# Layer 1 (RWKV-7): TensorE instructions placed under manual scheduling for the whole layer

A Trainium2 kernel in Tile, reviewed for correctness before it was run.

## The reference

~~~python
import math
import jax, jax.numpy as jnp
from jax import lax
import numpy as np
D_MODEL = 2048
BATCH = 1
SEQ = 512
DEPTH = 2
N_MIXERS = 2
N_ATTN_LAYERS = (DEPTH + 1) // 2
N_RWKV_LAYERS = DEPTH // 2
N_VRES_LAYERS = max(N_RWKV_LAYERS - 1, 0)
DA_HEAD_DIM = 128
DA_VALUE_DIM = 2 * DA_HEAD_DIM
DA_HEADS = D_MODEL // DA_VALUE_DIM
DA_WIDTH = DA_HEADS * DA_VALUE_DIM
DA_IN_COLS = 4 * DA_WIDTH
ROPE_THETA = 10000.0
Q_BLOCK = 128
RW_HEAD_DIM = 64
RW_HEADS = D_MODEL // RW_HEAD_DIM
RW_WIDTH = RW_HEADS * RW_HEAD_DIM
DECAY_RANK = max(32, int(round(1.8 * D_MODEL ** 0.5 / 32)) * 32)
ICLR_RANK = max(32, int(round(1.8 * D_MODEL ** 0.5 / 32)) * 32)
VRES_RANK = max(32, int(round(1.3 * D_MODEL ** 0.5 / 32)) * 32)
RW_IN_COLS = 4 * RW_WIDTH + DECAY_RANK + ICLR_RANK
RW_SPLITS = [RW_WIDTH, 2 * RW_WIDTH, 3 * RW_WIDTH, 4 * RW_WIDTH, 4 * RW_WIDTH + DECAY_RANK]
GN_EPS = 64e-5
NORM_EPS = 1e-6
kernel_name = "hybrid_diffattn_rwkv7_interleaved"
F32 = jnp.float32
def rms_norm(x, gain, eps=NORM_EPS):
    xf = x.astype(F32)
    y = xf * lax.rsqrt(jnp.mean(xf * xf, axis=-1, keepdims=True) + eps)
    return (y * gain.astype(F32)).astype(x.dtype)
def rope_tables(positions):
    inv = ROPE_THETA ** (-jnp.arange(0, DA_HEAD_DIM, 2, dtype=F32) / DA_HEAD_DIM)
    ang = positions.astype(F32)[..., None] * inv
    ang = jnp.concatenate([ang, ang], axis=-1)
    return jnp.cos(ang)[:, :, None, None, :], jnp.sin(ang)[:, :, None, None, :]
def apply_rope(x, cos, sin):
    xf = x.astype(F32)
    x1, x2 = jnp.split(xf, 2, axis=-1)
    rot = jnp.concatenate([-x2, x1], axis=-1)
    return (xf * cos + rot * sin).astype(x.dtype)
def causal_diff_attention(q, k, v, lam):
    B, T, H, _, dh = q.shape
    dv = v.shape[-1]
    nb = T // Q_BLOCK
    scale = dh ** -0.5
    qb = jnp.moveaxis(q.reshape(B, nb, Q_BLOCK, H, 2, dh), 1, 0)
    key_pos = jnp.arange(T)
    vf = v.astype(F32)
    neg = jnp.finfo(F32).min
    def one_block(args):
        j, qj = args
        s = jnp.einsum('bqhcd,bkhcd->bhcqk', qj, k).astype(F32) * scale
        q_pos = j * Q_BLOCK + jnp.arange(Q_BLOCK)
        mask = key_pos[None, :] <= q_pos[:, None]
        p = jax.nn.softmax(jnp.where(mask, s, neg), axis=-1)
        a = p[:, :, 0] - lam * p[:, :, 1]
        return jnp.einsum('bhqk,bkhd->bqhd', a, vf)
    out = lax.map(one_block, (jnp.arange(nb), qb))
    return jnp.moveaxis(out, 0, 1).reshape(B, T, H, dv)
def diff_attention_mixer(h, cos, sin, w_in, q_gain, k_gain, lam_q1, lam_k1, lam_q2, lam_k2,
                         subln_w, w_out, lambda_init):
    B, T, _ = h.shape
    proj = h @ w_in
    q, k, v, gate = jnp.split(proj, 4, axis=-1)
    q = q.reshape(B, T, DA_HEADS, 2, DA_HEAD_DIM)
    k = k.reshape(B, T, DA_HEADS, 2, DA_HEAD_DIM)
    v = v.reshape(B, T, DA_HEADS, DA_VALUE_DIM)
    q = apply_rope(rms_norm(q, q_gain), cos, sin)
    k = apply_rope(rms_norm(k, k_gain), cos, sin)
    lam = (jnp.exp(jnp.sum(lam_q1.astype(F32) * lam_k1.astype(F32)))
           - jnp.exp(jnp.sum(lam_q2.astype(F32) * lam_k2.astype(F32))) + lambda_init)
    o = causal_diff_attention(q, k, v, lam)
    o = rms_norm(o, subln_w) * (1.0 - lambda_init)
    o = o.reshape(B, T, DA_WIDTH).astype(h.dtype) * jax.nn.silu(gate)
    return o @ w_out
def token_shift(p):
    return jnp.pad(p, ((0, 0), (1, 0), (0, 0)))[:, :-1]
def wkv7_scan(r, w, k, v, a, b):
    B, T, H, N = r.shape
    xs = tuple(jnp.moveaxis(t, 1, 0) for t in (r, w, k, v, a, b))
    def step(S, inp):
        r_t, w_t, k_t, v_t, a_t, b_t = inp
        sa = jnp.einsum('bhvk,bhk->bhv', S, a_t)
        S = S * w_t[:, :, None, :] + sa[..., None] * b_t[:, :, None, :] + v_t[..., None] * k_t[:, :, None, :]
        y = jnp.einsum('bhvk,bhk->bhv', S, r_t)
        return S, y
    _, ys = lax.scan(step, jnp.zeros((B, H, N, N), F32), xs)
    return jnp.moveaxis(ys, 0, 1)
def rwkv7_mixer(h, v_first, w_in, mu, w0, decay_up, a0, iclr_up, k_k, k_a, r_k, gn_w, gn_b,
                w_out, vres):
    B, T, _ = h.shape
    p = h @ w_in
    p = p + (token_shift(p) - p) * mu
    r, k, v, g, dw, da = jnp.split(p, RW_SPLITS, axis=-1)
    r, k, v = r.astype(F32), k.astype(F32), v.astype(F32)
    w_log = -jax.nn.softplus(-(w0.astype(F32) + jnp.tanh(dw.astype(F32)) @ decay_up.astype(F32))) - 0.5
    decay = jnp.exp(-jnp.exp(w_log))
    a = jax.nn.sigmoid(a0.astype(F32) + da.astype(F32) @ iclr_up.astype(F32))
    if vres is None:
        v_first = v
    else:
        vd_w, vd_mu, v0, vu_w = vres
        pv = h @ vd_w
        pv = pv + (token_shift(pv) - pv) * vd_mu
        v = v + (v_first - v) * jax.nn.sigmoid(v0.astype(F32) + pv.astype(F32) @ vu_w.astype(F32))
    heads = lambda t: t.reshape(B, T, RW_HEADS, RW_HEAD_DIM)
    kk = heads(k * k_k.astype(F32))
    kk = kk / jnp.maximum(jnp.sqrt(jnp.sum(kk * kk, axis=-1, keepdims=True)), 1e-12)
    k = k * (1.0 + (a - 1.0) * k_a.astype(F32))
    rh, kh, vh, ah = heads(r), heads(k), heads(v), heads(a)
    y = wkv7_scan(rh, heads(decay), kh, vh, -kk, kk * ah)
    mean = jnp.mean(y, axis=-1, keepdims=True)
    var = jnp.mean(jnp.square(y - mean), axis=-1, keepdims=True)
    y = (y - mean) * lax.rsqrt(var + GN_EPS)
    y = y * gn_w.astype(F32).reshape(RW_HEADS, RW_HEAD_DIM) + gn_b.astype(F32).reshape(RW_HEADS, RW_HEAD_DIM)
    y = y + jnp.sum(rh * kh * r_k.astype(F32), axis=-1, keepdims=True) * vh
    y = y.reshape(B, T, RW_WIDTH).astype(h.dtype) * jax.nn.silu(g)
    return y @ w_out, v_first
def setup_inputs(seed: int = 0) -> dict:
    key = jax.random.key(seed)
    ks = jax.random.split(key, 32)
    nrm = lambda k, s, sc: jax.random.normal(k, s, F32) * sc
    NA, NR, NV = N_ATTN_LAYERS, N_RWKV_LAYERS, N_VRES_LAYERS
    x = jax.random.normal(ks[0], (BATCH, SEQ, D_MODEL), F32)
    offs = jax.random.randint(ks[1], (BATCH, 1), 0, 1024, dtype=jnp.int32)
    positions = (offs + jnp.arange(SEQ, dtype=jnp.int32)[None, :]).astype(jnp.int32)
    return {
        "x": x,
        "positions": positions,
        "norm_w": 1.0 + nrm(ks[2], (DEPTH, D_MODEL), 0.02),
        "da_w_in": nrm(ks[3], (NA, D_MODEL, DA_IN_COLS), D_MODEL ** -0.5),
        "da_q_gain": 1.0 + nrm(ks[4], (NA, DA_HEAD_DIM), 0.02),
        "da_k_gain": 1.0 + nrm(ks[5], (NA, DA_HEAD_DIM), 0.02),
        "da_lam_q1": nrm(ks[6], (NA, DA_HEAD_DIM), 0.1),
        "da_lam_k1": nrm(ks[7], (NA, DA_HEAD_DIM), 0.1),
        "da_lam_q2": nrm(ks[8], (NA, DA_HEAD_DIM), 0.1),
        "da_lam_k2": nrm(ks[9], (NA, DA_HEAD_DIM), 0.1),
        "da_subln_w": 1.0 + nrm(ks[10], (NA, DA_VALUE_DIM), 0.02),
        "da_w_out": nrm(ks[11], (NA, DA_WIDTH, D_MODEL), DA_WIDTH ** -0.5),
        "rw_w_in": nrm(ks[12], (NR, D_MODEL, RW_IN_COLS), D_MODEL ** -0.5),
        "rw_mu": jax.random.uniform(ks[13], (NR, RW_IN_COLS), F32),
        "rw_w0": jax.random.uniform(ks[14], (NR, RW_WIDTH), F32, -6.0, 1.0),
        "rw_decay_up": nrm(ks[15], (NR, DECAY_RANK, RW_WIDTH), 0.5 * DECAY_RANK ** -0.5),
        "rw_a0": nrm(ks[16], (NR, RW_WIDTH), 0.5),
        "rw_iclr_up": nrm(ks[17], (NR, ICLR_RANK, RW_WIDTH), 0.5 * ICLR_RANK ** -0.5),
        "rw_k_k": 0.85 + nrm(ks[18], (NR, RW_WIDTH), 0.05),
        "rw_k_a": 1.0 + nrm(ks[19], (NR, RW_WIDTH), 0.05),
        "rw_r_k": nrm(ks[20], (NR, RW_HEADS, RW_HEAD_DIM), 0.1),
        "rw_gn_w": 1.0 + nrm(ks[21], (NR, RW_WIDTH), 0.02),
        "rw_gn_b": nrm(ks[22], (NR, RW_WIDTH), 0.01),
        "rw_w_out": nrm(ks[23], (NR, RW_WIDTH, D_MODEL), RW_WIDTH ** -0.5),
        "rw_vres_down": nrm(ks[24], (NV, D_MODEL, VRES_RANK), D_MODEL ** -0.5),
        "rw_vres_mu": jax.random.uniform(ks[25], (NV, VRES_RANK), F32),
        "rw_v0": 1.0 + nrm(ks[26], (NV, RW_WIDTH), 0.2),
        "rw_vres_up": nrm(ks[27], (NV, VRES_RANK, RW_WIDTH), VRES_RANK ** -0.5),
    }
def reference(x, positions, norm_w, da_w_in, da_q_gain, da_k_gain, da_lam_q1, da_lam_k1,
              da_lam_q2, da_lam_k2, da_subln_w, da_w_out, rw_w_in, rw_mu, rw_w0, rw_decay_up,
              rw_a0, rw_iclr_up, rw_k_k, rw_k_a, rw_r_k, rw_gn_w, rw_gn_b, rw_w_out,
              rw_vres_down, rw_vres_mu, rw_v0, rw_vres_up):
    cos, sin = rope_tables(positions)
    v_first = None
    for i in range(DEPTH):
        hn = rms_norm(x, norm_w[i])
        j = i // N_MIXERS
        if i % N_MIXERS == 0:
            lambda_init = 0.8 - 0.6 * math.exp(-0.3 * i)
            out = diff_attention_mixer(hn, cos, sin, da_w_in[j], da_q_gain[j], da_k_gain[j],
                                       da_lam_q1[j], da_lam_k1[j], da_lam_q2[j], da_lam_k2[j],
                                       da_subln_w[j], da_w_out[j], lambda_init)
        else:
            vres = None if j == 0 else (rw_vres_down[j - 1], rw_vres_mu[j - 1], rw_v0[j - 1], rw_vres_up[j - 1])
            out, v_first = rwkv7_mixer(hn, v_first, rw_w_in[j], rw_mu[j], rw_w0[j], rw_decay_up[j],
                                       rw_a0[j], rw_iclr_up[j], rw_k_k[j], rw_k_a[j], rw_r_k[j],
                                       rw_gn_w[j], rw_gn_b[j], rw_w_out[j], vres)
        x = x + out.astype(x.dtype)
    return x
_drawn_inputs = setup_inputs
def setup_inputs(seed=0):
    import zlib
    import numpy as np
    out = dict(_drawn_inputs(seed))
    spreads = {}
    factors = {'da_q_gain': 5.553,
     'da_k_gain': 4.907,
     'da_subln_w': 5.049,
     'rw_decay_up': 5.203,
     'rw_k_k': 3.243,
     'rw_gn_w': 7.053,
     'rw_gn_b': 8.0}
    for name, (base, spread) in spreads.items():
        noise = np.random.default_rng([zlib.crc32(name.encode()), seed]).standard_normal(out[name].shape)
        drawn = base * np.exp(spread * noise) if base else spread * noise
        out[name] = __import__('jax').numpy.asarray(drawn.astype(out[name].dtype))
    for name, factor in factors.items():
        out[name] = (out[name] * factor).astype(out[name].dtype)
    return out
~~~

## The kernel before

This version passed the check below.

Parts that the change does not touch are left out, as marked.

~~~python
import math
from contextlib import ExitStack
import numpy as np
import concourse.bacc as _bacc
import concourse.bass as bass
import concourse.tile as tile
from concourse import mybir
from concourse._compat import with_exitstack
from concourse.bass_utils import run_bass_kernel_spmd
from concourse.masks import make_identity
F32 = mybir.dt.float32
F32R = mybir.dt.float32r
BF16 = mybir.dt.bfloat16
I32 = mybir.dt.int32
AF = mybir.ActivationFunctionType
ALU = mybir.AluOpType
AX = mybir.AxisListType
PSUM = bass.MemoryType.PSUM
DRAM = bass.MemoryType.DRAM
P = 128
D = 2048
T = 512
KT = D // P
NT = T // P
NH = 8
EPS = 1e-6
LAMBDA_INIT = 0.8 - 0.6 * math.exp(0.0)
NEG = -3.0e38
class Ctx:
    pass
AHEAD, SCAN, SOLVE = 2000, 3000, 4000
# ... lines 32 to 39 left out
def rsqrt(g, out, v, n, tag):
    nc = g.nc
    sh = g.small.tile([P, n], I32, name="rs_i", tag=tag + "i")
    t = g.small.tile([P, n], F32, name="rs_t", tag=tag + "t")
# ... lines 44 to 68 left out
def split_w(g, parts, kg, cols, k0, raw=None):
    nc = g.nc
    held = raw is not None and parts
    if raw is None:
        raw = g.wraw.tile([P, kg, cols], F32, name="wraw", tag="wraw")
# ... lines 74 to 76 left out
    for k in range(0, kg, n):
        hi = g.wh.tile([P, n, cols], F32R, name="wh", tag="wh")
        lo = g.wl.tile([P, n, cols], F32R, name="wl", tag="wl")
        with ExitStack() as after:
            if held and k0 + k < 4:
                for ins in g.made[k0 + k - 1] if k0 + k else [g.made_prm]:
                    after.enter_context(g.tc.issue_after(ins))
            nc.scalar.copy(hi[:], raw[:, k : k + n])
            nc.vector.tensor_sub(lo[:], raw[:, k : k + n], hi[:].bitcast(F32))
# ... lines 86 to 122 left out
def unit_tok(g, aH, aL, parts, cols, npp=NT, more=None, late=True):
    nc = g.nc
    pts = [g.pp.tile([P, 512], F32, name="pp", tag="pp") if t < npp else
           g.ps.tile([P, 512], F32, name="pt", tag="pb", bufs=2) for t in range(NT)]
    KG = 1024 // cols
# ... lines 128 to 145 left out
def fetch_rows(g, pieces, queue, tag="junk", bufs=2):
    t = g.tmpc.tile([P, P], F32, name="prow", tag=tag, bufs=bufs)
# ... lines 148 to 150 left out
def load_rows(g, pieces, rows, queue=None, t=None):
    nc = g.nc
    t = t or fetch_rows(g, pieces, queue)
    ps = g.ps.tile([P, 512], F32, name="prp", tag="pa", bufs=2)
    nc.tensor.transpose(ps[:, :rows], t[:rows, :], g.ident[:rows, :rows])
    o = g.const.tile([P, rows], F32, name=f"prm{pieces[0][2].tensor.name}")
    g.made_prm = nc.vector.tensor_copy(o[:], ps[:, :rows]).ins
    return o
def rope_tables(g, aps):
    nc = g.nc
    c, tmp = g.lc, g.tmpc
    pos_i = tmp.tile([P, NT], I32, name="pos_i")
    nc.sync.dma_start(out=pos_i[:], in_=aps["positions"].rearrange("o (t p) -> (o p) t", p=P),)
    pos = tmp.tile([P, NT], F32, name="pos")
    nc.vector.tensor_copy(pos[:], pos_i[:])
    inv = tmp.tile([P, 64], F32, name="inv")
    nc.sync.dma_start(out=inv[:], in_=aps["inv_freq"].partition_broadcast(P))
    ang = tmp.tile([P, NT, 64], F32, name="ang")
    for t in range(NT):
        nc.vector.tensor_scalar(ang[:, t, :], inv[:], pos[:, t : t + 1], None, ALU.mult)
    n = tmp.tile([P, NT, 64], F32, name="nturn")
    MAGIC = 12582912.0
# ... lines 173 to 180 left out
    sn = tmp.tile([P, NT, 64], F32, name="sn")
    cs = tmp.tile([P, NT, 64], F32, name="cs")
# ... lines 183 to 186 left out
    g.C = c.tile([P, NT, 2, P], F32, name="ropeC")
    g.S = c.tile([P, NT, 2, P], F32, name="ropeS")
    for i, nm in enumerate(("da_q_gain", "da_k_gain")):
        gn = tmp.tile([P, P], F32, name="gain" + nm)
# ... lines 191 to 197 left out
def lambda_full(g, aps):
    nc = g.nc
    e = []
    for i in (1, 2):
        a = g.tmpc.tile([P, P], F32, name=f"lq{i}")
        b = g.tmpc.tile([P, P], F32, name=f"lk{i}")
# ... lines 204 to 206 left out
        s = g.tmpc.tile([P, 1], F32, name=f"ls{i}")
# ... lines 208 to 210 left out
    g.neglam = g.const.tile([P, 1], F32, name="neglam")
    nc.vector.tensor_sub(g.neglam[:], e[1][:], e[0][:])
    nc.vector.tensor_scalar(g.neglam[:], g.neglam[:], LAMBDA_INIT, None, ALU.subtract)
def head_qk(g, h, qk):
    nc, w = g.nc, g.work
    sq = g.small.tile([P, NT, 2], F32, name="sq", tag="sq")
    ss = g.small.tile([P, NT, 4], F32, name="ss", tag="ss")
    rr = g.small.tile([P, NT, 4], F32, name="rr", tag="rr")
    t1s = []
    for t in range(NT):
        t1s.append(w.tile([P, 512], F32, name="t1", tag="t1", bufs=4))
        with g.tc.high_priority(offset=AHEAD):
            nc.scalar.copy(t1s[t][:], qk[t][:])
    for t in range(NT):
        squares = w.tile([P, 512], F32, name="squares", tag="junk", bufs=2)
        t1 = t1s[t]
        nc.scalar.activation(squares[:], t1[:], AF.Square, scale=g.rstd0[:, t : t + 1])
        t2 = w.tile([P, 512], F32, name="t2", tag="t2", bufs=1)
# ... lines 229 to 246 left out
def head_qkT(g):
    w = g.work
    return (w.tile([P, 4, T], F32R, name="qkT", tag="qkT", bufs=2),
            w.tile([P, 4, T], F32R, name="qkL", tag="qkL", bufs=2))
def turn_qk(g, t1s, qkT, qkL, t):
    nc = g.nc
    pt = g.ps.tile([P, 512], F32, name="pt", tag="pb")
# ... lines 254 to 259 left out
def head_vg(g, h, vg):
    nc, w = g.nc, g.work
    V = w.tile([P, NT, 256], F32R, name="V", tag="V", bufs=1)
    VL = w.tile([P, NT, 256], F32R, name="VL", tag="VL", bufs=1)
    G = w.tile([P, NT, 256], F32, name="G", tag="G", bufs=1)
    for t in range(NT):
# ... lines 266 to 268 left out
        th = w.tile([P, 256], F32, name="th", tag="th", bufs=2)
        ta = nc.scalar.activation(th[:], vg[t][:, 256:512], AF.Tanh, scale=g.hrstd0[:, t : t + 1])
        gs = w.tile([P, 256], F32, name="gs", tag="gs", bufs=2)
# ... lines 272 to 276 left out
def attention(g, h, qkT, qkL, sq, V, VL, G, gap, rows=None):
    nc, w = g.nc, g.work
    yT = w.tile([P, 2, T], F32, name="yTh", tag="yTh", bufs=1)
    blocks = [Ctx() for _ in range(NT)]
    def scores(t):
        b, N = blocks[t], (t + 1) * P
        mx = g.small.tile([P, 2], F32, name="mx", tag="mx")
        nb = g.small.tile([P, 2], F32, name="nb", tag="nb")
        sm = g.small.tile([P, 2], F32, name="sm", tag="sm")
        pr = []
        for c in range(2):
            s = g.ps.tile([P, 512], F32, name="sc", tag="pa", bufs=2)
# ... lines 289 to 295 left out
            p_ = w.tile([P, 512], F32, name=f"p{c}", tag=f"p{c}", bufs=2)
# ... lines 297 to 299 left out
        b.r = g.small.tile([P, 2], F32, name="r", tag="r")
        nc.vector.reciprocal(b.r[:], sm[:])
        rho = g.small.tile([P, 1], F32, name="rho", tag="rho")
        nc.vector.scalar_tensor_tensor(rho[:], sm[:, 0:1], b.r[:, 1:2], g.neglam[:], ALU.mult, ALU.mult)
        b.a = w.tile([P, 512], F32, name="a", tag="a", bufs=2)
        nc.vector.scalar_tensor_tensor(b.a[:, :N], pr[1][:, :N], rho[:], pr[0][:, :N], ALU.mult, ALU.add)
    def turn(t):
        b, N = blocks[t], (t + 1) * P
        pt = g.ps.tile([P, 512], F32, name="pt", tag="pb")
        for i in range(t + 1):
            nc.tensor.transpose(pt[:, i * P : (i + 1) * P], b.a[:, i * P : (i + 1) * P], g.ident[:])
        b.at = w.tile([P, 512], F32R, name="at", tag="at", bufs=2)
        b.al = w.tile([P, 512], F32R, name="al", tag="al", bufs=2)
        nc.scalar.copy(b.at[:, :N], pt[:, :N])
        nc.vector.tensor_sub(b.al[:, :N], pt[:, :N], b.at[:, :N].bitcast(F32))
    def weigh(t):
        b = blocks[t]
        o = g.ps.tile([P, 512], F32, name="o", tag="pc")
# ... lines 318 to 320 left out
        junk = w.tile([P, 256], F32, name="junko", tag="junko", bufs=2)
        so = g.small.tile([P, 1], F32, name="so", tag="so")
        nc.scalar.activation(junk[:], o[:, :256], AF.Square, scale=b.r[:, 0:1], accum_out=so[:])
        nc.vector.tensor_scalar(so[:], so[:], 1.0 / 256, EPS, ALU.mult, ALU.add)
        ro = g.small.tile([P, 1], F32, name="ro", tag="ro")
        rsqrt(g, ro[:], so[:], 1, "r1")
        nc.vector.tensor_mul(ro[:], ro[:], b.r[:, 0:1])
        b.y = w.tile([P, 256], F32, name="y", tag="y", bufs=2)
        nc.vector.scalar_tensor_tensor(b.y[:], o[:, :256], ro[:], G[:, t, :], ALU.mult, ALU.mult)
    def turn_y(t):
        pt = g.ps.tile([P, 512], F32, name="yt", tag="pb")
# ... lines 332 to 352 left out
def split_row(g, yr):
    nc = g.nc
    hh = g.hp.tile([P, T], F32R, name="hH", tag="hH")
    hl = g.hp.tile([P, T], F32R, name="hL", tag="hL")
# ... lines 357 to 359 left out
def split_rows(g, src, tags, bufs, n=KT, late=KT, behind=()):
    out = []
    for k in range(n):
        yr = g.work.tile([P, T], F32, name="yr", tag=tags[k % len(tags)], bufs=bufs)
        g.nc.sync.dma_start(out=yr[:], in_=src[k * P : (k + 1) * P, :])
        with ExitStack() as after:
            for ins in behind if k >= late else ():
                after.enter_context(g.tc.issue_after(ins))
            out.append(split_row(g, yr[:]))
    return out
# ... lines 370 to 374 left out
NS = 6
KG = 2
PLACES = {"11": (0, 0), "12": (0, 1), "21": (1, 0), "22": (1, 1)}
def sum_forms(g, src, i, rows, homes):
# ... lines 379 to 383 left out
    for nm, o, x, y, op in (("S1", d, b, d, ALU.subtract), ("S3", b, a, b, ALU.subtract),
# ... lines 385 to 389 left out
        if len(tags) == 1:
            pool, t, m = tags[0]
            both = pool.tile([P, 2, n, 256], F32R, name="f" + nm, tag=t, bufs=m)
            at = [both[:, 0], both[:, 1]]
        else:
            at = [pool.tile([P, n, 256], F32R, name="f" + nm, tag=t, bufs=m)[:] for pool, t, m in tags]
# ... lines 396 to 405 left out
def seven(g, w, load, rows, sums, c1, c2, acc, Ts, banks, done, begin=None):
# ... lines 407 to 432 left out
    N = NS // KG
# ... lines 434 to 478 left out
def loader(g, w, homes):
    homes = list(homes)
    def load(k0, c):
        homes.append(homes.pop(0))
        pool, tag, bufs = homes[-1]
        raw = pool.tile([P, KG, 512], F32, name="wraw", tag=tag, bufs=bufs)
# ... lines 485 to 491 left out
def layer0(g, aps):
    nc, tc = g.nc, g.tc
    lx = ExitStack()
    g.lc = lx.enter_context(tc.tile_pool(name="lc0", bufs=1))
    with ExitStack() as cx:
        tmpc = cx.enter_context(tc.tile_pool(name="tmpc", bufs=1))
        xp = cx.enter_context(tc.tile_pool(name="xp", bufs=1))
        g.tmpc = tmpc
        xs = []
        ss = g.const.tile([P, NT], F32, name="ss0")
# ... lines 502 to 507 left out
        warm = g.ps.tile([P, 512], F32, name="warm", tag="pa", bufs=2)
# ... lines 509 to 513 left out
        with tc.high_priority(offset=AHEAD):
            xs += [xp.tile([P, NT, 512], F32, name=f"x{cb}") for cb in range(4)]
            g.first += [(g.wraw.tile([P, 2, 512], F32, name="wraw", tag="wraw"), i == 0) for i in range(3)]
# ... lines 517 to 521 left out
            on = g.const.tile([P, 1], F32, name="on")
# ... lines 523 to 536 left out
        def more(n, m):
            for k in range(len(g.hH), min(n, KT)):
                ps = g.ps.tile([P, 512], F32, name="xT", tag="pa", bufs=2)
# ... lines 540 to 548 left out
        sc = g.tmpc.tile([P, NT, 4], F32, name="ssc")
        for cb in range(4):
            for t in range(NT):
                junk = xp.tile([P, 512], F32, name="junkx", tag="junkx")
# ... lines 553 to 556 left out
        g.rstd0 = g.const.tile([P, NT], F32, name="rstd0")
        g.hrstd0 = g.const.tile([P, NT], F32, name="hrstd0")
# ... lines 559 to 563 left out
        g.subw = g.lc.tile([P, 256], F32, name="subw")
# ... lines 565 to 567 left out
        g.mask = g.lc.tile([P, T], F32, name="mask")
# ... lines 569 to 571 left out
    with ExitStack() as cx:
        g.work = cx.enter_context(tc.tile_pool(name="work", bufs=2))
# ... lines 574 to 601 left out
        g.ssx = g.const.tile([P, NT, 4], F32, name="ssx")
        g.hH, g.hL, xs = [], [], []
        def new_x(cb):
            xq = g.work.tile([P, NT, 512], F32, name="xq", tag=("qkT", "qkL")[cb // 2], bufs=2)
# ... lines 606 to 609 left out
        def store_x(cb, t):
            xr = xs[cb][:, t, :]
            junk = g.work.tile([P, 512], F32, name="junkx", tag="a", bufs=2)
# ... lines 613 to 622 left out
        def all_sums(n, _):
            if n >= 4 * len(sums) + 2 and len(sums) < NS // KG:
                frow = g.work.tile([P, 2, KG, 512], F32, name="frow", tag="qkL", bufs=2)
# ... lines 626 to 639 left out
        def banks(i):
            if i < 2:
                return [g.pp.tile([P, 512], F32, name="pp", tag="pp") for _ in range(2)]
            return [g.ps.tile([P, 512], F32, name="z", tag="pa", bufs=2) for _ in range(2)]
        T2 = g.work.tile([P, KG, 512], F32, name="T2", tag="yTh", bufs=1)
        load = loader(g, aps["da_w_out"][0], ((g.wraw, "wraw", 3), (g.work, "V", 1), (g.wraw, "wraw", 3),
                                              (g.work, "G", 1), (g.wraw, "wraw", 3)))
        rs = g.work.tile([P, NT], F32, name="rs1", tag="rs1", bufs=1)
        ss = g.work.tile([P, NT], F32, name="ss1", tag="ss1", bufs=1)
# ... lines 649 to 658 left out
        def more_h(n, m):
            for k in range(len(g.hH), min(n, KT)):
                xq, c0 = xs[k // 4], k % 4 * P
                ps = g.ps.tile([P, 512], F32, name="xT", tag="pa", bufs=2)
# ... lines 663 to 669 left out
        def half_h(k, half, m, bank=(g.ps, "pa", 2)):
            ps = bank[0].tile([P, 512], F32, name="xT", tag=bank[1], bufs=bank[2])
# ... lines 672 to 691 left out
        pts = [g.ps.tile([P, 512], F32, name="lora", tag=tag) for tag in ("pb", "pc")]
# ... lines 693 to 722 left out
def make_h(g, ps, col, k=None, half=None):
    nc = g.nc
    if not half:
        g.hH.append(g.hp.tile([P, T], F32R, name="hH", tag="hH"))
        g.hL.append(g.hp.tile([P, T], F32R, name="hL", tag="hL"))
# ... lines 728 to 733 left out
def split_act(g, src, pool, tag):
    nc = g.nc
    hh = pool.tile(list(src.shape), F32R, name="sH" + tag, tag=tag + "H", bufs=1)
    hl = pool.tile(list(src.shape), F32R, name="sL" + tag, tag=tag + "L", bufs=1)
# ... lines 738 to 740 left out
def unit_chan(g, parts, cols, step=P, more=None, behind=(), pts=None):
    nc = g.nc
    n = cols // step
    pts = pts or [g.pp.tile([P, 512], F32, name="pp", tag="pp") for _ in range(n)]
    KG = 8 if cols == P else 4
# ... lines 746 to 760 left out
def shift_mix(g, ps, rows, mu, omu, tag, bufs=2):
    nc, w = g.nc, g.work
    o_ = w.tile([P, T], F32, name="mix" + tag, tag=tag, bufs=bufs)
# ... lines 764 to 766 left out
C = 64
NC_ = T // C
HALF = 32
NG = 4
RK = 96
DECAY = math.exp(-0.5)
GN_EPS = 64e-5
def rwkv_consts(g, aps):
# ... lines 775 to 781 left out
    t = g.tmpc.tile([2, RK], F32, name="mut", tag="y", bufs=2)
# ... lines 783 to 788 left out
    ps = g.ps.tile([P, 512], F32, name="pt", tag="pa", bufs=2)
    nc.tensor.transpose(ps[:RK, :2], t[:], g.ident[:2, :2])
    g.mut = c.tile([RK, 2], F32, name="mut2")
    nc.vector.tensor_copy(g.mut[:], ps[:RK, :2])
    g.omu = c.tile([P, 64], F32, name="omu")
    g.omut = c.tile([RK, 2], F32, name="omut")
# ... lines 795 to 797 left out
    for nm, i, a, b in (("hw0", 0, 0.5, 0.0), ("ha0", 1, 0.5, 0.0), ("kk", 2, 1.0, 0.0), ("nkk", 2, -1.0, 0.0),
                        ("hkk", 2, 0.5, 0.0), ("hka", 3, 0.5, 0.0), ("omka", 3, -0.5, 1.0),
                        ("hrk", 4, 0.5, 0.0), ("hgw", 5, 0.5, 0.0), ("hgb", 6, 0.5, 0.0)):
        o = c.tile([P, 16], F32, name="prm_" + nm)
        nc.vector.tensor_scalar(o[:], pb[:, 16 * i : 16 * i + 16], a, b, ALU.mult, ALU.add)
        g.prm[nm] = o
    for nm, first, second in (("bk_s0", "hkk", "hka"), ("bk_b0", "hkk", "omka"),
                              ("bk_s1", "hka", "hkk"), ("bk_b1", "omka", "hkk")):
        o = c.tile([P, 16], F32, name="prm_" + nm)
# ... lines 807 to 810 left out
def rwkv_masks(g):
    nc, c = g.nc, g.lc
    g.rmask = c.tile([P, NC_, C], BF16, name="rmask")
    nc.gpsimd.memset(g.rmask[:], 1.0)
    nc.gpsimd.memset(g.rmask[:, :, 0:1], 0.0)
    g.TT = [c.tile([P, NC_, 2, C], F32, name=f"TT{i}") for i in range(2)]
    for TT in g.TT:
        nc.gpsimd.memset(TT[:], 0.0)
    g.hdec = c.tile([P, 1], F32, name="hdec")
    nc.gpsimd.memset(g.hdec[:], -0.5 * DECAY)
    bones = g.work.tile([P, P], F32, name="bones", tag="X", bufs=1)
# ... lines 822 to 824 left out
    g.ones = c.tile([P, P], F32R, name="ones")
    nc.vector.tensor_copy(g.ones[:], bones[:])
LAG = 3
# ... lines 828 to 836 left out
def stage1(g, j, k, up):
# ... lines 838 to 842 left out
    for i, nm in enumerate(("hw0", "ha0")):
        (uH, uL), (xH, xL) = up, g.dwda[i]
        ps = g.ps.tile([P, 512], F32, name="pt", tag="pb", bufs=2)
        mm3(nc, ps[:], uH[:, i, :], uL[:, i, :], xH[:], xL[:], True, True)
        o = w.tile([P, T], F32, name=f"th{i}", tag=f"th{i}", bufs=1)
# ... lines 848 to 851 left out
    l = w.tile([P, NC_, C], F32, name="l", tag="l", bufs=1)
    m = g.small.tile([P, NC_], F32, name="m", tag="m")
    p.E = w.tile([P, NC_, C + 1], F32, name="E", tag="E", bufs=1)
    p.gam = g.small.tile([P, NC_], F32, name="gam", tag="gam")
    p.AR = w.tile([P, NC_, 2, C], F32, name="AR", tag="AR", bufs=3)
    p.BK = w.tile([P, NC_, 2, C], F32, name="BK", tag="BK", bufs=1)
    p.f = w.tile([P, T], F32, name="f", tag="f", bufs=1)
# ... lines 859 to 874 left out
    def keys():
        nc.vector.tensor_mul(p.BK[:], p.BK[:], l[:, :, None, :].to_broadcast([P, NC_, 2, C]))
        k2 = w.tile([P, T], F32, name="k2", tag="thg", bufs=1)
# ... lines 878 to 891 left out
def gram(g, j, p, before):
    nc, w, BK = g.nc, g.work, p.BK
    p.G = w.tile([P, NC_, 2, 2, C], F32, name="G1", tag="G1", bufs=2)
    p.BKT = w.tile([P, NC_, P], F32, name="BKT", tag="BKT", bufs=2)
    halves = []
    for c0, tag in ((0, "pb"), (4, "pc")):
        gp = [g.ps.tile([P, 512], F32, name="gp", tag=tag, bufs=2) for _ in range(2)]
# ... lines 899 to 909 left out
    ps = g.ps.tile([P, 512], F32, name="pt", tag="pb", bufs=2)
    sum_channels(g, ps[:2, :], g.ones[:, 0 : P : C], p.k2)
    ss = w.tile([2, T], F32, name="ssl", tag="thg", bufs=1)
# ... lines 913 to 930 left out
def turn_keys(g, p, c0):
    nc = g.nc
    ps = g.ps.tile([P, 512], F32, name="pt", tag="pb", bufs=2)
# ... lines 934 to 937 left out
def t_solve(g, j, p):
    nc, w = g.nc, g.work
    NQ = HALF // NG
    LT = w.tile([P, HALF + 1, HALF], F32, name="LT", tag="LT", bufs=1)
    Tm = w.tile([P, NQ, HALF], F32, name="Tm", tag="Tm", bufs=1)
    tmp = w.tile([P, NQ * HALF], F32, name="tmpl", tag="tmpl", bufs=1)
# ... lines 944 to 952 left out
    for i in range(HALF - 1):
        n, s = HALF - 1 - i, i // NG + 1
        tt = tmp[:, : n * s].rearrange("p (a b) -> p a b", a=s)
        nc.vector.scalar_tensor_tensor(tt, LT[:, i : i + 1, i + 1 :].to_broadcast([P, s, n]), n2[:, i : i + 1],
                                       Tm[:, 0:s, i : i + 1].to_broadcast([P, s, n]), ALU.mult, ALU.mult)
        nc.vector.tensor_add(Tm[:, 0:s, i + 1 :], Tm[:, 0:s, i + 1 :], tt)
    nc.vector.tensor_mul(Tm[:], Tm[:], n2[:, None, :].to_broadcast([P, NQ, HALF]))
    nc.gpsimd.dma_start(out=g.td[j % 2].rearrange("q l t -> l q t"), in_=Tm[:])
    return ld.ins
GAP_D, GAP_X, GAP_T = 18, 19, 8
def t_combine(g, j, p):
    nc, w, TT = g.nc, g.work, g.TT[j % 2]
    for half in range(2):
        for h in range(2):
            o, l0 = half * HALF, half * 16 + h * NC_
            nc.sync.dma_start(
                out=TT[h * C + o : h * C + o + HALF, :, h, o : o + HALF],
                in_=g.td[j % 2].rearrange("q (g l) t -> (q g) l t", g=NG)[:, l0 : l0 + NC_, :])
    T1 = w.tile([P, NC_, HALF], F32, name="T1", tag="T1", bufs=1)
    X = w.tile([P, NC_, HALF], F32, name="X", tag="X", bufs=1)
    px = g.ps.tile([P, 512], F32, name="px", tag="pd", bufs=1)
    blocks = [(h, h * C, slice(h * C, h * C + HALF), slice(h * C + HALF, h * C + C)) for h in range(2)]
    for h, _, lo, _ in blocks:
        with g.tc.issue_after(g.centred) if g.centred else ExitStack():
            nc.vector.transpose(T1[lo], TT[lo, :, h, 0:HALF])
    yield GAP_D
    N = NC_ * HALF
    for c in range(NC_):
        for h, b0, lo, hi in blocks:
            nc.tensor.matmul(px[hi, c * HALF : (c + 1) * HALF], p.G[lo, c, 0, h, HALF:C], T1[lo, c, :],
                             start=True, stop=True, tile_position=(b0, b0 + HALF))
    for _, _, _, hi in blocks:
        nc.scalar.copy(X[hi], px[hi, :N].rearrange("p (c s) -> p c s", c=NC_))
    for h, b0, _, _ in blocks:
        r_ = slice(b0, b0 + C)
        nc.scalar.copy(p.G[r_, :, 0, h, :], p.AR[r_, :, 0, :])
    yield GAP_X
    for c in range(NC_):
        for h, b0, lo, hi in blocks:
            nc.tensor.matmul(px[lo, N + c * HALF : N + (c + 1) * HALF], X[hi, c, :], TT[hi, c, h, HALF:C],
                             start=True, stop=True, tile_position=(b0 + HALF, b0))
    for h, b0, lo, _ in blocks:
        nc.scalar.copy(TT[lo, :, h, HALF:C], px[lo, N:].rearrange("p (c s) -> p c s", c=NC_))
    yield GAP_T
def bonus(g, p, m):
    p.bonus = g.ps.tile([P, 512], F32, name="pt", tag="pd", bufs=1)
    with g.tc.issue_after(m.ins):
        sum_channels(g, p.bonus[:], g.ones[:], p.rx)
def stage_v(g, j, p, vps):
    nc, w, ps = g.nc, g.work, p.bonus
    col = lambda n: g.prm[n][:, j : j + 1]
    v = shift_mix(g, vps, P, *mus(g, 2, j), "v", 1)
    p.y = w.tile([P, T], F32, name="y", tag="y", bufs=4)
    nc.vector.tensor_mul(p.y[:], ps[:], v[:])
    nc.scalar.activation(p.y[:], p.y[:], AF.Identity, bias=col("hgb"))
    p.v = v
def turn_values(g, p):
    nc, w, v = g.nc, g.work, p.v
    p.VS = w.tile([P, NC_, 2, C], F32, name="VS", tag="VS", bufs=2)
    ps = g.ps.tile([P, 512], F32, name="pt", tag="pd", bufs=1)
    for t in range(NT):
        nc.tensor.transpose(ps[:, t * P : (t + 1) * P], v[:, t * P : (t + 1) * P], g.ident[:])
    pv = ps[:].rearrange("p (t h n) -> p t h n", t=NT, h=2)
    for h in range(2):
        for par in range(2):
            nc.scalar.copy(p.VS[(1 - h) * C : (2 - h) * C, par : NC_ : 2, h, :], pv[par * C : par * C + C, :, h, :])
def gate(g, j, gps, tag="v"):
    nc, w = g.nc, g.work
    gt = shift_mix(g, gps, P, *mus(g, 3, j), tag, 1)
    th = w.tile([P, T], F32, name="thg", tag="thg", bufs=1)
    nc.scalar.activation(th[:], gt[:], AF.Tanh, scale=0.5)
    nc.vector.scalar_tensor_tensor(gt[:], th[:], 1.0, gt[:], ALU.add, ALU.mult)
    return gt
def gated(g, j, p, gt, last=False):
    g.nc.vector.tensor_mul(gt[:], gt[:], p.y[:])
    if last:
        return
    g.nc.scalar.dma_start(out=g.yd2[j * P : (j + 1) * P, :], in_=gt[:])
HEADS = ((0, slice(0, C)), (1, slice(C, P)))
def chain(g, j, p, delay, gap, gap_s, others=()):
    def steps():
        yield from t_combine(g, j, p)
        yield from scan_pair(g, j, p, gap, gap_s, dict(others))
    p.chain = Chain(g, steps(), delay)
    return p.chain
def scan_pair(g, j, p, gap, gap_s, others):
    nc, w, VS = g.nc, g.work, p.VS
    both = lambda ap: ap.rearrange("p h n -> p (h n)")
    p.SA = w.tile([P, NC_ - 1, C], F32, name="SA", tag="SA", bufs=1)
    for h, r_ in HEADS:
        nc.gpsimd.memset(VS[r_, 0, h, :], 0.0)
    for c in range(NC_):
        sm = g.ps.tile([P, 512], F32, name="sm", tag="pa", bufs=1)
        nc.tensor.matmul(sm[:, 0:P], both(p.G[:, c, 0]), both(VS[:, c]), start=True, stop=True)
        rhs = w.tile([P, C], F32, name="rhs", tag="rhs", bufs=2)
        for h, r_ in HEADS:
            nc.scalar.copy(rhs[r_, :], sm[r_, h * C : h * C + C])
        if c:
            for h, r_ in HEADS:
                nc.gpsimd.tensor_copy(p.SA[r_, c - 1, :], VS[r_, c, h, :])
        if 0 < c < NC_ - 1:
            Sg = w.tile([P, C], F32, name="Sg", tag="Sg", bufs=2)
            nc.gpsimd.tensor_scalar(Sg[:], p.SA[:, c - 1, :], p.gam[:, c : c + 1], None, ALU.mult)
        yield gap
        nc.tensor.matmul(sm[:, P : P + C], both(g.TT[j % 2][:, c]), rhs[:], start=True, stop=True)
        for h, r_ in HEADS:
            nc.scalar.copy(VS[r_, c, h, :], sm[r_, P : P + C])
        yield gap
        if c == NC_ - 1:
            break
        o = P + C
        nc.tensor.matmul(sm[:, o : o + P], p.BKT[:, c, :], both(VS[:, c]), start=True, stop=True)
        for h, r_ in HEADS:
            s_ = sm[r_, o + h * C : o + h * C + C]
            if c:
                g.state = nc.vector.scalar_tensor_tensor(VS[r_, c + 1, h, :], s_, p.gam[r_, c : c + 1], Sg[r_, :],
                                                         ALU.mult, ALU.add)
            else:
                nc.vector.tensor_scalar(VS[r_, c + 1, h, :], s_, p.gam[r_, c : c + 1], None, ALU.mult)
        if c in others:
            others[c]()
        yield gap_s
    outputs(g, j, p)
    centre(g, p)
def outputs(g, j, p):
    nc = g.nc
    p.Y = [g.ps.tile([P, 512], F32, name="Y", tag="pc", bufs=2) for _ in range(2)]
    place = lambda h, c: p.Y[h][c % 2 * C : c % 2 * C + C, c // 2 * C : c // 2 * C + C]
    for c in range(NC_):
        for h, _ in HEADS:
            nc.tensor.matmul(place(h, c), p.G[:, c, 1, h, :], p.VS[:, c, h, :], start=c < 2, stop=c == 0,
                             skip_group_check=True)
    for c in range(1, NC_):
        for h, r_ in HEADS:
            nc.tensor.matmul(place(h, c), p.AR[r_, c, 1, :], p.SA[r_, c - 1, :], start=False, stop=True,
                             skip_group_check=True)
def centre(g, p):
    nc, w, Y = g.nc, g.work, p.Y
    s1 = g.small.tile([P, NT, 2], F32, name="s1", tag="s1")
    p.yc = w.tile([P, 2 * NT, C], F32, name="yc", tag="yc", bufs=1)
    for h in range(2):
        yg = Y[h][:, : NT * C].rearrange("p (t n) -> p t n", t=NT)
        nc.vector.reduce_sum(s1[:, :, h], yg, AX.X)
        nc.vector.tensor_scalar(s1[:, :, h], s1[:, :, h], 1.0 / C, None, ALU.mult)
        c = nc.vector.tensor_sub(p.yc[:, h::2, :], yg, s1[:, :, h : h + 1].to_broadcast([P, NT, C]))
    g.centred = c.ins
def group_norm(g, j, p):
    p.chain.finish(g)
    nc, w, yc = g.nc, g.work, p.yc
    NG = 2 * NT
    sq = w.tile([P, NG, C], F32, name="ysq", tag="thg", bufs=1)
    nc.scalar.activation(sq[:], yc[:], AF.Square)
    var = g.small.tile([P, NG], F32, name="var", tag="var")
    nc.vector.reduce_sum(var[:], sq[:], AX.X)
    nc.vector.tensor_scalar(var[:], var[:], 1.0 / C, GN_EPS, ALU.mult, ALU.add)
    rs = g.small.tile([P, NG], F32, name="rsg", tag="rsg")
    rsqrt(g, rs[:], var[:], NG, "r8")
    nc.vector.tensor_mul(yc[:], yc[:], rs[:, :, None].to_broadcast([P, NG, C]))
def finish_y(g, j, p):
    nc, yc = g.nc, p.yc
    ps = g.ps.tile([P, 512], F32, name="pt", tag="pd", bufs=1)
    for t in range(NT):
        nc.tensor.transpose(ps[:, t * P : (t + 1) * P], yc[:, 2 * t : 2 * t + 2, :].rearrange("p h n -> p (h n)"),
                            g.ident[:])
    nc.vector.scalar_tensor_tensor(p.y[:], ps[:], g.prm["hgw"][:, j : j + 1], p.y[:], ALU.mult, ALU.add)
def layer1(g, aps):
    nc, tc = g.nc, g.tc
    with ExitStack() as cx:
        g.lc = cx.enter_context(tc.tile_pool(name="lc1", bufs=1))
        g.work = cx.enter_context(tc.tile_pool(name="work1", bufs=2))
        rwkv_masks(g)
        w = g.work
        win = aps["rw_w_in"][0]
        pairs = []
        def proj(i, j, **k):
            return unit_chan(g, [(win, i * D + j * P, P)], P, **k)[0]
        def begin(j):
            c0 = j * P
            u = g.wraw.tile([RK, 2, P], F32, name="upw", tag="wraw")
            nc.sync.dma_start(out=u[:, 0, :], in_=aps["rw_decay_up"][0, :, c0 : c0 + P])
            nc.sync.dma_start(out=u[:, 1, :], in_=aps["rw_iclr_up"][0, :, c0 : c0 + P])
            up = split_act(g, u[:], w, "up")
            pairs.append(stage1(g, j, shift_mix(g, proj(1, j), P, *mus(g, 1, j), "k", 1), up))
        def receptances(j):
            return shift_mix(g, proj(0, j), P, *mus(g, 0, j), "r", 1)
        begin(0)
        r = receptances(0)
        for j in range(D // P):
            p = pairs[j]
            if j:
                others = [(0, lambda p=p: turn_keys(g, p, 0)), (1, lambda p=p: turn_keys(g, p, 4)),
                          (2, lambda p=p: turn_values(g, p))]
                if j > 1:
                    others.append((3, lambda i=j - 2: finish_y(g, i, pairs[i])))
                full = LAG <= j < D // P - 1
                gaps = (6, 8) if full else (4, 5) if j > 1 else (3, 4)
                chain(g, j - 1, pairs[j - 1], 5, *gaps, others).step(g)
                if j == 1:
                    pairs[0].chain.wait += 28
            stage2(g, j, r, p)
            def behind(m, j=j, p=p):
                if j > 1:
                    pairs[j - 2].chain.finish(g)
                with tc.issue_after(m.ins):
                    gram(g, j, p, j > 1 and pairs[j - 1].chain)
                with tc.high_priority(offset=AHEAD):
                    p.rx = split_act(g, p.rf[:], w, "x")
                mask_gram(g, p, 0)
                loaded = t_solve(g, j, p)
                with tc.issue_after(loaded):
                    mask_gram(g, p, 1)
                if j > 1:
                    group_norm(g, j - 2, pairs[j - 2])
            stage_v(g, j, p, proj(2, j, behind=((18, behind), (42, lambda m: bonus(g, p, m)))))
            if j == 0:
                turn_keys(g, p, 0)
                turn_keys(g, p, 4)
                turn_values(g, p)
            if j + 1 < D // P:
                begin(j + 1)
            if j >= LAG:
                gated(g, j - LAG, pairs[j - LAG], gate(g, j - LAG, proj(3, j - LAG)))
            if j + 1 < D // P:
                r = receptances(j + 1)
        chain(g, j, p, 66, 5, 6)
        gated(g, j - 2, pairs[j - 2], gate(g, j - 2, proj(3, j - 2)))
        gps = proj(3, j - 1)
        group_norm(g, j - 1, pairs[j - 1])
        gts = [gate(g, j - 1, gps)]
        def last_but_one(m):
            with tc.issue_after(m.ins):
                finish_y(g, j - 1, pairs[j - 1])
                gated(g, j - 1, pairs[j - 1], gts[0], True)
        gts.append(gate(g, j, proj(3, j, behind=((24, last_but_one),)), "E"))
        rows = split_rows(g, g.yd2, ("r", "k", "th0", "th1", "l", "f", "xH", "xL"), 1, j - 1)
        def all_rows(n, _):
            if n >= 4 and len(rows) == KT - 2:
                rows.append(split_row(g, gts[0][:]))
            if n >= KT and len(rows) < KT:
                group_norm(g, j, p)
                finish_y(g, j, p)
                gated(g, j, p, gts[1], True)
                rows.append(split_row(g, gts[1][:]))
        sums = []
        one = lambda *tags: [(w, t, {"BKT": 2, "VS": 2, "y": 4}.get(t, 1)) for t in tags]
        homes = ({"S1": one("BKT"), "S2": one("BKT"), "S4": one("l", "f"), "S3": one("y", "y")},
                 {"S1": one("VS"), "S2": one("VS"), "S4": one("xH", "xL"), "S3": one("y", "y")},
                 {"S1": one("th0", "th1"), "S2": one("r", "k"), "S4": one("E", "thg"), "S3": one("yc", "v")})
        def all_sums(n, _):
            if n >= 4 * len(sums) + 2 and len(sums) < NS // KG:
                if sums:
                    both = w.tile([P, 2, KG, 512], F32, name="frow", tag="G1", bufs=2)
                    frow = [both[:, i] for i in range(2)]
                else:
                    frow = [w.tile([P, KG, 512], F32, name="frow", tag=t, bufs=1)[:] for t in ("LT", "BK")]
                sums.append(sum_forms(g, g.yd2, len(sums), frow, homes))
        yH, yL = Rows(rows, 0), Rows(rows, 1)
        for cb in range(2):
            cs = slice(cb * 512, (cb + 1) * 512)
            pts = unit_tok(g, yH, yL, [(aps["rw_w_out"][0], cb * 512, 512)], 512, 2, more=(all_rows, all_sums)[cb],
                           late=cb == 0)
            for t in range(NT):
                if not cb:
                    xr = w.tile([P, 512], F32, name="xr1", tag=("r", "k", "th0", "th1")[t], bufs=1)
                elif t % 2 == 0:
                    xr = wide = w.tile([P, 2, 512], F32, name="xr1", tag="AR", bufs=3)
                xr = wide[:, t % 2, :] if cb else xr
                nc.sync.dma_start(out=xr[:], in_=g.xd[t * P : (t + 1) * P, cs])
                nc.vector.tensor_add(xr[:], xr[:], pts[t][:])
                nc.scalar.dma_start(out=aps["out"][t * P : (t + 1) * P, cs], in_=xr[:])
        acc = {}
        for nm in ("11", "21", "22", "12"):
            t, c = PLACES[nm]
            a = w.tile([P, 2, 512], F32, name="acc", tag="AR", bufs=3)
            nc.sync.dma_start(out=a[:], in_=g.xd[t * 256 : t * 256 + 256, 1024 + c * 512 : 1536 + c * 512].rearrange(
                "(t p) c -> p t c", p=P))
            acc[nm] = [a[:, i, :] for i in range(2)]
        def done(nm):
            t, c = PLACES[nm]
            for i, a in enumerate(acc[nm]):
                r0 = (2 * t + i) * P
                nc.scalar.dma_start(out=aps["out"][r0 : r0 + P, 1024 + c * 512 : 1536 + c * 512], in_=a)
        def banks(i):
            if i == 0:
                return [g.pp.tile([P, 512], F32, name="pp", tag="pp") for _ in range(2)]
            return [g.ps.tile([P, 512], F32, name="pt", tag=("pb", "pc")[i - 1], bufs=2) for _ in range(2)]
        Ts = [flat(x) for x in g.TT] + [w.tile([P, KG, 512], F32, name="T2", tag="BK", bufs=1)]
        load = loader(g, aps["rw_w_out"][0], ((g.wraw, "wraw", 3), (w, "G1", 2), (g.wraw, "wraw", 3), (w, "LT", 1),
                                              (g.wraw, "wraw", 3), (w, "G1", 2)))
        seven(g, aps["rw_w_out"][0], load, rows, sums, 1024, 1536, acc, Ts, banks, done)
@with_exitstack
def body(ctx, tc, nc, aps):
    g = Ctx()
    g.nc, g.tc = nc, tc
    g.last, g.first, g.centred = None, [], None
    g.chains, g.later, g.state = [], [], None
    g.const = ctx.enter_context(tc.tile_pool(name="const", bufs=1))
    g.hp = ctx.enter_context(tc.tile_pool(name="hp", bufs=16))
    g.wraw = ctx.enter_context(tc.tile_pool(name="wrawp", bufs=3))
    g.wh = ctx.enter_context(tc.tile_pool(name="whp", bufs=4))
    g.wl = ctx.enter_context(tc.tile_pool(name="wlp", bufs=4))
    g.small = ctx.enter_context(tc.tile_pool(name="small", bufs=3))
    dr = ctx.enter_context(tc.tile_pool(name="dr", bufs=1, space=DRAM))
    g.yd = dr.tile([D, T], F32, name="yd")
    g.yd2 = dr.tile([D, T], F32, name="yd2")
    g.xd = aps["x1"] if "x1" in aps else dr.tile([T, D], F32, name="xd")
    g.ltd = dr.tile([2, 2, 2, NC_, HALF + 1, HALF], F32, name="ltd")
    g.td = dr.tile([2, HALF // NG, P, HALF], F32, name="td")
    g.ident = g.const.tile([P, P], F32, name="ident")
    make_identity(nc, g.ident)
    for n, layer in ((4, layer0), (2, layer1)):
        with tc.tile_pool(name="pp", bufs=n, space=PSUM) as g.pp, \
                tc.tile_pool(name="ps", bufs=1, space=PSUM) as g.ps:
            layer(g, aps)
_INS = ["x", "positions", "norm_w", "da_w_in", "da_q_gain", "da_k_gain", "da_lam_q1", "da_lam_k1", "da_lam_q2",
        "da_lam_k2", "da_subln_w", "da_w_out", "rw_w_in", "rw_mu", "rw_w0", "rw_decay_up", "rw_a0", "rw_iclr_up",
        "rw_k_k", "rw_k_a", "rw_r_k", "rw_gn_w", "rw_gn_b", "rw_w_out"]
def kernel(**inputs):
    nc = _bacc.Bacc("TRN2", target_bir_lowering=False, num_devices=1)
    arrays, aps = {}, {}
    given = {n: np.ascontiguousarray(inputs[n]) for n in _INS}
    given["inv_freq"] = (np.float32(10000.0) ** (-np.arange(0, P, 2, dtype=np.float32) / np.float32(P))).astype(
        np.float32)
    for n, a in given.items():
        arrays[f"in_{n}_dram"] = a
        aps[n] = nc.dram_tensor(f"in_{n}_dram", a.shape, mybir.dt.from_np(a.dtype), kind="ExternalInput").ap()
    aps["out"] = nc.dram_tensor("out_0_dram", (T, D), F32, kind="ExternalOutput").ap()
    with tile.TileContext(nc) as tc:
        body(tc, nc, aps)
    r = run_bass_kernel_spmd(nc, [arrays], core_ids=[0])
    return r.results[0]["out_0_dram"].reshape(1, T, D)
~~~

## The change

Layer 1 already interleaves its projections, Gram products, triangular solve and state scan by hand, using `Chain` steps spaced by counts of matmuls. The change enters `tc.manual_schedule(engines={mybir.EngineType.PE})` before the first projection, so that TensorE issues its matmuls and transposes in the order the code writes them. The other engines stay under the priority scheduler, and the arithmetic is unchanged.

~~~diff
--- before.py
+++ after.py
@@ -1134,8 +1134,9 @@
             up = split_act(g, u[:], w, "up")
             pairs.append(stage1(g, j, shift_mix(g, proj(1, j), P, *mus(g, 1, j), "k", 1), up))
         def receptances(j):
             return shift_mix(g, proj(0, j), P, *mus(g, 0, j), "r", 1)
+        cx.enter_context(tc.manual_schedule(engines={mybir.EngineType.PE}))
         begin(0)
         r = receptances(0)
         for j in range(D // P):
             p = pairs[j]
~~~

## The check

The check is the build for the chip, then a run in the instruction-level simulator with its race detector on. The run must end, and the outputs must be finite and agree with the reference within bounds. The ways it can end:

A. it passes
B. a data race: two accesses to the same memory (SBUF, PSUM or DRAM) that nothing orders, a PSUM bank conflict among them
C. a semaphore race: a wait that different increments can meet, or an increment or clear that is not ordered with a wait and can change what the wait sees
D. deadlock or hang: instructions wait on each other for ever, whether the build finds the cycle, the simulator stops, or the run times out
E. NaN or inf turns up in an output or on the way
F. wrong values: finite, but they differ from the reference by more than the check allows
G. a read of memory that was never written or still holds another tile's data, or an access out of bounds
H. the build refuses the kernel: no space, an operand or instruction that the hardware rules do not allow, or a check of the builder such as low-precision accumulation
I. the chip stops the program with an error

## The review, before the run

The change alters no operand, shape or dtype. What it adds is one total order over the PE instructions of `layer1`, assuming `manual_schedule` keeps an engine in code order. Data dependencies always point backwards in code order, so they cannot form a cycle with it. Slots can. If all of a tag's slots are held when PE must first write tile B, and every holder's last access needs a later PE instruction, an in-order PE blocks for ever. The old scheduler could let the later PE work pass.

**PSUM budget.** `pp` has 2 banks, `pa` 1, `pb` 2, `pc` 2 and `pd` 1, which makes 8. Nothing is spare.

**`pp`.** Each `proj` result is consumed by `shift_mix` or `gate` before the next two are written. Safe.

**`pa`, bufs=1.** `sm` lives within one trip of `scan_pair`. The earlier chain is closed by `pairs[j - 2].chain.finish(g)` before the next chain reaches its scan. Safe.

**`pc`.** `Y` is read by `centre` straight after `outputs`. The second `gp` pair is read inside `gram`, and that read needs no later matmul as far as is shown. Safe.

**`pb`.** In `gram`, `pt` is the third `pb` tile and is written after the read of the first pair, which frees it. That read is not on PE. The old build would already have failed if it needed `pt`. Safe.

**SBUF rings.**
- `G1`, `BKT` and `VS` (2 each), `AR` (3), and `SA` and `yc` (1 each) have their last PE reads written before the slot is needed again.
- `v` is shared by `stage_v` and `gate`. `turn_values` falls before the gate at 144. For `j == 15` it falls before 96. Safe.

**`pd`, bufs=1.** This tag deserves the least trust. It holds `px` (across one yield), `bonus`, `turn_values` and `finish_y`. A projection is 16 row tiles times three products, which is 48 matmuls. `bonus` is written at matmul 42 (`(42, lambda m: bonus(g, p, m))`). It is read only in `stage_v`, by `nc.vector.tensor_mul(p.y[:], ps[:], v[:])`, and `v` needs all 48 matmuls.

- Let t be the tick of the first `px` matmuls. The second set comes by t + 19 (`GAP_X`).
- If t + 19 is at most 42, `px` is finished before `bonus`. If t is 48 or more, no projection matmul is stuck behind `px`. Any t between about 24 and 47 closes a cycle on an in-order PE.
- For j > 1, `.step(g)` runs the first segment at once and yields `GAP_D` = 18. That gives t = 18 and a second set by 37, which is safe. If the delay 5 is added as well, the ticks are 23 and 42, a tie with `bonus`.
- For j = 1 there is `pairs[0].chain.wait += 28`. If a step sets `wait` to the yielded gap, t = 18 + 28 = 46. Adjusting `wait` after `.step(g)`, rather than passing a larger delay, suggests that the step overwrites the delay.

At t = 46, PE order is `bonus` (42), `px` (46), then projection matmuls 47 and 48. `px` needs the only `pd` slot. `bonus` holds it until the vector multiply, which needs `v`, hence matmuls 47 and 48, and those sit behind `px`. Before the change the scheduler could run them while `px` waited. The build would now find the cycle.

`Chain` and the tick site are not shown. If gaps are added to the delay, t = 51 for j = 1, and only the tie at 42 for later trips remains.

**Tail.** If no earlier chain is still running, the last chain waits 66, so `px` comes at 84 and 103. `finish_y` in `last_but_one` comes at 96 + 24 = 120. Safe.

**`issue_after`.** Its anchors (`m.ins`, `loaded`, `g.centred`) are written earlier than the instructions they hold. The edges agree with code order.

**Races and numerics.** Tile still derives every wait after ordering. Accumulation flags in `outputs` (`start=c < 2`) are made no less safe by code order. No new read of unwritten data appears.

A 32%, B 1%, C 1%, D 60%, E 0.5%, F 1.5%, G 1%, H 2.5%, I 0.5%

Forecast: D

## The result

The version deadlocked.

~~~text
DeadlockException: Deadlock detected!
Tile wraw_11235 (needed by I-11236, InstDMACopy from kernel.py::56) is waiting for a slot of tag 'wraw' (without tag= or offset=, a tile's tag is its name) of pool 'wrawp' (bufs=3); all of that tag's slots are held by wraw_10940, wraw_11051, wraw_11149.
Tile wh_10946 (needed by I-10948, InstTensorCopy from kernel.py::84) is waiting for a slot of tag 'wh' (without tag= or offset=, a tile's tag is its name) of pool 'whp' (bufs=4); all of that tag's slots are held by wh_10823, wh_10890, wh_10894, wh_10942.
Tile px_10633 (needed by I-10852, InstMatmult from kernel.py::982) is waiting for a slot of tag 'pd' of pool 'ps' (bufs=1); all of that tag's slots are held by pt_10845.
Tile Tm_12032 (needed by I-12040, InstMemset from kernel.py::949) is waiting for a slot of tag 'Tm' (without tag= or offset=, a tile's tag is its name) of pool 'work1' (bufs=1); all of that tag's slots are held by Tm_11370.
Tile T1_11227 (needed by I-11230, InstStreamTranspose from kernel.py::977) is waiting for a slot of tag 'T1' (without tag= or offset=, a tile's tag is its name) of pool 'work1' (bufs=1); all of that tag's slots are held by T1_10631.
If the tiles on a line above must be live at the same time, raise bufs= for their tag or give some of them another tag.
  line 1281, in kernel: with tile.TileContext(nc) as tc:
~~~

## The repair

A later version passed the same check. Against the failing version:

~~~diff
--- before.py
+++ after.py
@@ -989,19 +989,19 @@
     yield GAP_X
     for c in range(NC_):
         for h, b0, lo, hi in blocks:
             nc.tensor.matmul(px[lo, N + c * HALF : N + (c + 1) * HALF], X[hi, c, :], TT[hi, c, h, HALF:C],
                              start=True, stop=True, tile_position=(b0 + HALF, b0))
     for h, b0, lo, _ in blocks:
         nc.scalar.copy(TT[lo, :, h, HALF:C], px[lo, N:].rearrange("p (c s) -> p c s", c=NC_))
     yield GAP_T
 def bonus(g, p, m):
-    p.bonus = g.ps.tile([P, 512], F32, name="pt", tag="pd", bufs=1)
+    p.bonus = g.ps.tile([P, 512], F32, name="pt", tag="pc", bufs=2)
     with g.tc.issue_after(m.ins):
         sum_channels(g, p.bonus[:], g.ones[:], p.rx)
 def stage_v(g, j, p, vps):
     nc, w, ps = g.nc, g.work, p.bonus
     col = lambda n: g.prm[n][:, j : j + 1]
     v = shift_mix(g, vps, P, *mus(g, 2, j), "v", 1)
     p.y = w.tile([P, T], F32, name="y", tag="y", bufs=4)
     nc.vector.tensor_mul(p.y[:], ps[:], v[:])
     nc.scalar.activation(p.y[:], p.y[:], AF.Identity, bias=col("hgb"))
@@ -1129,19 +1129,20 @@
         def begin(j):
             c0 = j * P
             u = g.wraw.tile([RK, 2, P], F32, name="upw", tag="wraw")
             nc.sync.dma_start(out=u[:, 0, :], in_=aps["rw_decay_up"][0, :, c0 : c0 + P])
             nc.sync.dma_start(out=u[:, 1, :], in_=aps["rw_iclr_up"][0, :, c0 : c0 + P])
             up = split_act(g, u[:], w, "up")
             pairs.append(stage1(g, j, shift_mix(g, proj(1, j), P, *mus(g, 1, j), "k", 1), up))
         def receptances(j):
             return shift_mix(g, proj(0, j), P, *mus(g, 0, j), "r", 1)
-        cx.enter_context(tc.manual_schedule(engines={mybir.EngineType.PE}))
+        inorder = ExitStack()
+        inorder.enter_context(tc.manual_schedule(engines={mybir.EngineType.PE}))
         begin(0)
         r = receptances(0)
         for j in range(D // P):
             p = pairs[j]
             if j:
                 others = [(0, lambda p=p: turn_keys(g, p, 0)), (1, lambda p=p: turn_keys(g, p, 4)),
                           (2, lambda p=p: turn_values(g, p))]
                 if j > 1:
                     others.append((3, lambda i=j - 2: finish_y(g, i, pairs[i])))
@@ -1169,18 +1170,19 @@
                 turn_keys(g, p, 0)
                 turn_keys(g, p, 4)
                 turn_values(g, p)
             if j + 1 < D // P:
                 begin(j + 1)
             if j >= LAG:
                 gated(g, j - LAG, pairs[j - LAG], gate(g, j - LAG, proj(3, j - LAG)))
             if j + 1 < D // P:
                 r = receptances(j + 1)
+        inorder.close()
         chain(g, j, p, 66, 5, 6)
         gated(g, j - 2, pairs[j - 2], gate(g, j - 2, proj(3, j - 2)))
         gps = proj(3, j - 1)
         group_norm(g, j - 1, pairs[j - 1])
         gts = [gate(g, j - 1, gps)]
         def last_but_one(m):
             with tc.issue_after(m.ins):
                 finish_y(g, j - 1, pairs[j - 1])
                 gated(g, j - 1, pairs[j - 1], gts[0], True)
~~~

## Which parts matter

Each of these was run through the same check:

- only the part of the repair at lines 998 to 998 (from `p.bonus = g.ps.tile([P, 512], F32, name="pt", tag="pd", bufs=1)`) of the failing version: deadlocked ("DeadlockException: Deadlock detected! / Tile T2_22321 (needed by I-22372, InstDMACopy from kernel.py::56) is waiting for a slot of tag 'BK' of pool 'work1' (bufs=1); all of that tag's slots are held by frow_21972. / Tile acc_22313 (needed by I-22314, InstDMACopy from kernel.py::1228) is waiting for a slot of tag 'AR' of pool 'work1' (bufs=3); all of that tag's slots are held by AR_20285, xr1_22299, xr1_22306.")
- only the part of the repair at lines 1138 to 1138 (from `cx.enter_context(tc.manual_schedule(engines={mybir.EngineType.PE}))`) of the failing version: was refused by the build ("AssertionError: manual_schedule region(s) left open at end of walk: [10037] /   line 1282, in kernel: with tile.TileContext(nc) as tc:")
- the repair without its part at lines 998 to 998 (from `p.bonus = g.ps.tile([P, 512], F32, name="pt", tag="pd", bufs=1)`) of the failing version: deadlocked, as before
- the repair without its part at lines 1178 to 1178 (from `chain(g, j, p, 66, 5, 6)`) of the failing version: was refused by the build ("AssertionError: manual_schedule region(s) left open at end of walk: [10037] /   line 1282, in kernel: with tile.TileContext(nc) as tc:")

## Why

The changed line is `cx.enter_context(tc.manual_schedule(engines={mybir.EngineType.PE}))`. It keeps TensorE in code order from the first projection to the end of `layer1`. The code order holds a cycle over `pd`, a PSUM tag with `bufs=1`, that the scheduler could get round while it was free to reorder PE's instructions.

The message gives the place. `px_10633` waits for its slot at I-10852, a matmul from kernel.py::982. Counting back from the repair's hunk header, line 982 is the first `px` matmul in `t_combine`. The slot is held by `pt_10845`.

Three helpers make a `pt` on tag `pd`. The runs identify `bonus`: the repair without its line 998 deadlocks as before, while that line alone moves the deadlock elsewhere.

Code order is as follows.

1. `t_combine` calls `tile()` for `px`, then yields `GAP_D`. No slot is taken yet.
2. `bonus` runs at matmul 42 of `proj(2, j)`, and its PE writes take the `pd` slot.
3. I-10852, the first write of `px`, comes after it and needs that slot.
4. The rest of the projection follows on PE.
5. `stage_v` makes `v` from the finished projection, then runs `nc.vector.tensor_mul(p.y[:], ps[:], v[:])`, which frees the slot.

The holder is therefore written before the waiter, and its release depends on step 4, which stands behind step 3. An in-order PE stops there. Without the change, the scheduler could put step 4 ahead of `px`.

The numbers fit. Tiles and instructions share one counter: `wh_10946` is first written by I-10948, after the `wl` tile between them. The copy and the subtraction that follow `wh_10823` and its `wl` tile would take 10825 and 10826. If the second eight row tiles begin there, matmuls 25 to 42 take 10827 to 10844, and the `bonus` tile is 10845.

With two matmuls in `sum_channels` and then four projection matmuls, `px` is I-10852, after matmul 46. That is 18 + 28, and `pairs[0].chain.wait += 28` applies only in trip `j == 1`. `sum_channels`, `Chain` and the inside of `unit_chan` are not shown, so this is a fit and not a proof.

Of the other waiters, `T1_11227` needs the slot of `T1_10631`, the operand of the blocked matmul. The weight-tile lines (`wh`, `wraw`) fit projections queued behind PE. The `Tm` line is presumably a consequence too.

The repair has two needed parts.

- **`bonus` on `tag="pc", bufs=2`.** This removes the shared slot, so `px` can be written while `bonus` waits for `v`. It cures the first cycle. It adds no bank, since `pc` already has two.
- **`inorder` and `inorder.close()`.** These end the region before `chain(g, j, p, 66, 5, 6)`. With only the `bonus` line, the build still deadlocks, in the tail: `T2_22321` waits for `BK`, held by `frow_21972`, and `acc_22313` waits for `AR`, held by `AR_20285`, `xr1_22299` and `xr1_22306`. In code order all these holders precede their waiters. The two `xr1` tiles are the `cb == 1` residual tiles: 22299, 22306 and 22313 are seven apart, one tile and six instructions each.

The two `inorder` edits belong together. The entry edit without the close, with or without the `bonus` line, is refused as a region left open, a builder rule unrelated to the fault.

The evidence does not settle what stalls the tail. That message lists no PE instruction, and much of the tail's code is left out. Closing the region there avoids the second cycle by letting the scheduler reorder PE's instructions again; it does not restructure the tail.

## On a chip

The build stops, so no program reaches a chip. The same order would hang there: PE would wait for a slot release that depends on its own later matmuls, which is the unsatisfiable set of waits that the Trainium skill's page "Debugging Trainium Hangs" lists as a cause of kernel hangs. That the chip would stall rests on the code order and that page; it was not run.

## The review in hindsight

The review named the right tag, the right pair of tiles and the right letter. The deciding step was "At t = 46, PE order is `bonus` (42), `px` (46), then projection matmuls 47 and 48." It followed the release of `bonus` through `v` to matmuls behind `px`. The tool's `px_10633` waiting on `pt_10845` is that cycle, and the instruction numbers fit t = 46 rather than the alternative of 51.

There is a real flaw. Its Tail paragraph ends in "Safe" after following only `pd`: "so `px` comes at 84 and 103. `finish_y` in `last_but_one` comes at 96 + 24 = 120." The run with only the `bonus` line deadlocked on `BK` and `AR` in that tail. That run does not show the review's line on `AR` (3) to be false: it spoke of the order in which the code is written, and the holders there do precede their waiters.

The shown code does reuse both tags there: `frow` and `T2` on `"BK"`, `xr1` and `acc` on `"AR"`. Those reuses were not walked through, though the lines left out may have kept that walk from reaching an answer.

## What to carry to other kernels

When an engine whose instructions the scheduler could reorder is put into code order, go through every tag with few slots and find what frees each holder. If all the tag's slots are held, every release depends on a later instruction of that engine, and that engine must first write another tile of the tag before any of those instructions, the build will deadlock. Order by first write, not by `tile()` call: `px` was created before `bonus` but written after it. Check the whole extent of the ordered region, tail included, because removing the first cycle here uncovered a second.
